# Overlapping the memory transposes with the last input-projection panel, with PSUM banks swapped for the input projections and earlier staging for attention

A Trainium2 kernel in raw Bass, reviewed for correctness before it was run.

## The reference

~~~python
import math
import jax, jax.numpy as jnp
from jax import lax
import numpy as np
D_MODEL = 2048
BATCH = 1
SEQ = 256
DEPTH = 1
MEM_LEN = 256
MEM_HEADS = 4
MEM_HEAD_DIM = D_MODEL // MEM_HEADS
BLOCK_Q = 128
SB_HEADS = 8
SB_HEAD_DIM = D_MODEL // 16
SB_WIDTH = SB_HEADS * SB_HEAD_DIM
DIFF_HEADS = 8
DIFF_V_DIM = D_MODEL // 16
DIFF_QK_DIM = DIFF_V_DIM // 2
DIFF_Q_WIDTH = DIFF_HEADS * 2 * DIFF_QK_DIM
DIFF_WIDTH = DIFF_HEADS * DIFF_V_DIM
MIX_WIDTH = SB_WIDTH + DIFF_WIDTH
IN_SPLITS = (SB_WIDTH, SB_WIDTH, SB_WIDTH, DIFF_Q_WIDTH, DIFF_Q_WIDTH, DIFF_WIDTH)
IN_WIDTH = sum(IN_SPLITS)
ROPE_DIM = DIFF_QK_DIM // 4
ROPE_THETA = 500000.0
PEER_HEADS = 8
N_KEYS = 128
N_EXPERTS = N_KEYS * N_KEYS
PEER_TOPK = 16
PEER_QUERY_DIM = 256
PEER_HALF = PEER_QUERY_DIM // 2
PEER_TOKEN_BLOCK = 128
LN_EPS = 1e-5
RMS_EPS = 1e-6
DEEPNORM_ALPHA = (2 * DEPTH) ** 0.25
DEEPNORM_BETA = (8 * DEPTH) ** -0.25
kernel_name = "hybrid_stickbreak_diffattn_peer_deepnorm"
def layer_norm(x, g, b):
    xf = x.astype(jnp.float32)
    mu = jnp.mean(xf, axis=-1, keepdims=True)
    var = jnp.mean(jnp.square(xf - mu), axis=-1, keepdims=True)
    return ((xf - mu) * lax.rsqrt(var + LN_EPS) * g.astype(jnp.float32)
            + b.astype(jnp.float32)).astype(x.dtype)
def rms_norm(x, g):
    xf = x.astype(jnp.float32)
    xf = xf * lax.rsqrt(jnp.mean(jnp.square(xf), axis=-1, keepdims=True) + RMS_EPS)
    return (xf * g.astype(jnp.float32)).astype(x.dtype)
def rope_partial(t, positions):
    half = ROPE_DIM // 2
    inv_freq = jnp.power(ROPE_THETA, -jnp.arange(half, dtype=jnp.float32) * 2.0 / ROPE_DIM)
    ang = positions.astype(jnp.float32)[:, None] * inv_freq[None, :]
    cos = jnp.cos(ang).astype(t.dtype)
    sin = jnp.sin(ang).astype(t.dtype)
    t1 = t[..., :half]
    t2 = t[..., half:ROPE_DIM]
    rest = t[..., ROPE_DIM:]
    return jnp.concatenate([t1 * cos - t2 * sin, t2 * cos + t1 * sin, rest], axis=-1)
def to_query_blocks(t):
    b, h, s, d = t.shape
    return t.reshape(b, h, s // BLOCK_Q, BLOCK_Q, d).transpose(2, 0, 1, 3, 4)
def from_query_blocks(o):
    nb, b, h, q, d = o.shape
    return o.transpose(1, 0, 3, 2, 4).reshape(b, nb * q, h, d)
def stick_breaking_attention(q, k, v):
    s_len, d = q.shape[2], q.shape[3]
    scale = 1.0 / math.sqrt(d)
    key_pos = jnp.arange(s_len)
    starts = jnp.arange(s_len // BLOCK_Q) * BLOCK_Q
    def block(args):
        qb, start = args
        z = jnp.einsum('bhqd,bhkd->bhqk', qb, k).astype(jnp.float32) * scale
        q_pos = start + jnp.arange(BLOCK_Q)
        before = key_pos[None, :] < q_pos[:, None]
        log_beta = jax.nn.log_sigmoid(z)
        log_keep = jnp.where(before, jax.nn.log_sigmoid(-z), 0.0)
        log_stick = lax.cumsum(log_keep, axis=3, reverse=True) - log_keep
        w = jnp.where(before, jnp.exp(log_beta + log_stick), 0.0)
        return jnp.einsum('bhqk,bhkd->bhqd', w.astype(v.dtype), v)
    return from_query_blocks(lax.map(block, (to_query_blocks(q), starts)))
def differential_attention(q1, k1, q2, k2, v, lam):
    s_len = q1.shape[2]
    scale = 1.0 / math.sqrt(DIFF_QK_DIM)
    key_pos = jnp.arange(s_len)
    starts = jnp.arange(s_len // BLOCK_Q) * BLOCK_Q
    def block(args):
        q1b, q2b, start = args
        q_pos = start + jnp.arange(BLOCK_Q)
        causal = key_pos[None, :] <= q_pos[:, None]
        s1 = jnp.einsum('bhqd,bhkd->bhqk', q1b, k1).astype(jnp.float32) * scale
        s2 = jnp.einsum('bhqd,bhkd->bhqk', q2b, k2).astype(jnp.float32) * scale
        p1 = jax.nn.softmax(jnp.where(causal, s1, -jnp.inf), axis=-1)
        p2 = jax.nn.softmax(jnp.where(causal, s2, -jnp.inf), axis=-1)
        w = p1 - lam * p2
        return jnp.einsum('bhqk,bhkd->bhqd', w.astype(v.dtype), v)
    out = lax.map(block, (to_query_blocks(q1), to_query_blocks(q2), starts))
    return from_query_blocks(out)
def hybrid_mixer(x, positions, w_in, sb_norm_gain, df_lambda, df_subln_gain, w_o, lambda_init):
    b, s, _ = x.shape
    proj = x @ w_in
    offsets = list(np.cumsum(IN_SPLITS)[:-1])
    sb_q, sb_k, sb_v, df_q, df_k, df_v = jnp.split(proj, offsets, axis=-1)
    def heads(t, h, d):
        return t.reshape(b, s, h, d).transpose(0, 2, 1, 3)
    sb_o = stick_breaking_attention(heads(sb_q, SB_HEADS, SB_HEAD_DIM),
                                    heads(sb_k, SB_HEADS, SB_HEAD_DIM),
                                    heads(sb_v, SB_HEADS, SB_HEAD_DIM))
    sb_o = rms_norm(sb_o, sb_norm_gain)
    dq = df_q.reshape(b, s, DIFF_HEADS, 2, DIFF_QK_DIM).transpose(3, 0, 2, 1, 4)
    dk = df_k.reshape(b, s, DIFF_HEADS, 2, DIFF_QK_DIM).transpose(3, 0, 2, 1, 4)
    q1, q2 = rope_partial(dq[0], positions), rope_partial(dq[1], positions)
    k1, k2 = rope_partial(dk[0], positions), rope_partial(dk[1], positions)
    lf = df_lambda.astype(jnp.float32)
    lam = (jnp.exp(jnp.sum(lf[0] * lf[1])) - jnp.exp(jnp.sum(lf[2] * lf[3]))
           + lambda_init)
    df_o = differential_attention(q1, k1, q2, k2, heads(df_v, DIFF_HEADS, DIFF_V_DIM), lam)
    df_o = rms_norm(df_o, df_subln_gain) * (1.0 - lambda_init)
    mixed = jnp.concatenate([sb_o.reshape(b, s, SB_WIDTH),
                             df_o.reshape(b, s, DIFF_WIDTH)], axis=-1)
    return mixed @ w_o
def memory_cross_attention(x, mem, w_mq, w_mkv, w_mo):
    b, s, _ = x.shape
    m = mem.shape[1]
    q = (x @ w_mq).reshape(b, s, MEM_HEADS, MEM_HEAD_DIM)
    kv = (mem @ w_mkv).reshape(b, m, 2, MEM_HEADS, MEM_HEAD_DIM)
    k, v = kv[:, :, 0], kv[:, :, 1]
    scores = jnp.einsum('bshd,bmhd->bhsm', q, k).astype(jnp.float32) / math.sqrt(MEM_HEAD_DIM)
    p = jax.nn.softmax(scores, axis=-1)
    o = jnp.einsum('bhsm,bmhd->bshd', p.astype(v.dtype), v).reshape(b, s, D_MODEL)
    return o @ w_mo
def peer_ffn(x, w_pq, sub_keys, expert_u, expert_v):
    b, s, d = x.shape
    q = (x @ w_pq).reshape(b, s, PEER_HEADS, 2, PEER_HALF)
    s1 = jnp.einsum('bshd,nd->bshn', q[..., 0, :], sub_keys[0]).astype(jnp.float32)
    s2 = jnp.einsum('bshd,nd->bshn', q[..., 1, :], sub_keys[1]).astype(jnp.float32)
    v1, i1 = lax.top_k(s1, PEER_TOPK)
    v2, i2 = lax.top_k(s2, PEER_TOPK)
    cand = (v1[..., :, None] + v2[..., None, :]).reshape(b, s, PEER_HEADS, PEER_TOPK * PEER_TOPK)
    cand_idx = (i1[..., :, None] * N_KEYS + i2[..., None, :]).reshape(
        b, s, PEER_HEADS, PEER_TOPK * PEER_TOPK)
    top, pos = lax.top_k(cand, PEER_TOPK)
    idx = jnp.take_along_axis(cand_idx, pos, axis=-1)
    g = jax.nn.softmax(top, axis=-1)
    n_blk = (b * s) // PEER_TOKEN_BLOCK
    xb = x.reshape(n_blk, PEER_TOKEN_BLOCK, d)
    ib = idx.reshape(n_blk, PEER_TOKEN_BLOCK, PEER_HEADS, PEER_TOPK)
    gb = g.reshape(n_blk, PEER_TOKEN_BLOCK, PEER_HEADS, PEER_TOPK)
    def block(args):
        xt, it, gt = args
        u = jnp.take(expert_u, it, axis=0)
        h = jnp.einsum('chkd,cd->chk', u, xt).astype(jnp.float32)
        a = gt * jax.nn.gelu(h, approximate=False)
        vv = jnp.take(expert_v, it, axis=0)
        return jnp.einsum('chk,chkd->cd', a.astype(x.dtype), vv)
    return lax.map(block, (xb, ib, gb)).reshape(b, s, d)
def setup_inputs(seed: int = 0) -> dict:
    key = jax.random.key(seed)
    ks = jax.random.split(key, 24)
    f32 = jnp.float32
    beta = DEEPNORM_BETA
    nrm = lambda k, shape: jax.random.normal(k, shape, dtype=f32)
    col_scale = jnp.concatenate([jnp.ones((2 * SB_WIDTH,), f32), beta * jnp.ones((SB_WIDTH,), f32),
                                 jnp.ones((2 * DIFF_Q_WIDTH,), f32), beta * jnp.ones((DIFF_WIDTH,), f32)])
    mkv_scale = jnp.concatenate([jnp.ones((D_MODEL,), f32), beta * jnp.ones((D_MODEL,), f32)])
    return {
        "x": nrm(ks[0], (BATCH, SEQ, D_MODEL)),
        "mem": nrm(ks[1], (BATCH, MEM_LEN, D_MODEL)),
        "w_in": nrm(ks[2], (DEPTH, D_MODEL, IN_WIDTH)) * (D_MODEL ** -0.5) * col_scale,
        "sb_norm_gain": 1.0 + 0.02 * nrm(ks[3], (DEPTH, SB_HEADS, SB_HEAD_DIM)),
        "df_lambda": 0.1 * nrm(ks[4], (DEPTH, 4, DIFF_QK_DIM)),
        "df_subln_gain": 1.0 + 0.02 * nrm(ks[5], (DEPTH, DIFF_V_DIM)),
        "w_o": nrm(ks[6], (DEPTH, MIX_WIDTH, D_MODEL)) * (MIX_WIDTH ** -0.5) * beta,
        "ln1_gain": 1.0 + 0.02 * nrm(ks[7], (DEPTH, D_MODEL)),
        "ln1_bias": 0.02 * nrm(ks[8], (DEPTH, D_MODEL)),
        "w_mq": nrm(ks[9], (DEPTH, D_MODEL, D_MODEL)) * (D_MODEL ** -0.5),
        "w_mkv": nrm(ks[10], (DEPTH, D_MODEL, 2 * D_MODEL)) * (D_MODEL ** -0.5) * mkv_scale,
        "w_mo": nrm(ks[11], (DEPTH, D_MODEL, D_MODEL)) * (D_MODEL ** -0.5) * beta,
        "ln2_gain": 1.0 + 0.02 * nrm(ks[12], (DEPTH, D_MODEL)),
        "ln2_bias": 0.02 * nrm(ks[13], (DEPTH, D_MODEL)),
        "w_pq": nrm(ks[14], (DEPTH, D_MODEL, PEER_HEADS * PEER_QUERY_DIM)) * (D_MODEL ** -0.5),
        "peer_sub_keys": nrm(ks[15], (DEPTH, 2, N_KEYS, PEER_HALF)) * (PEER_HALF ** -0.5),
        "peer_u": nrm(ks[16], (DEPTH, N_EXPERTS, D_MODEL)) * (D_MODEL ** -0.5),
        "peer_v": nrm(ks[17], (DEPTH, N_EXPERTS, D_MODEL)) * beta,
        "ln3_gain": 1.0 + 0.02 * nrm(ks[18], (DEPTH, D_MODEL)),
        "ln3_bias": 0.02 * nrm(ks[19], (DEPTH, D_MODEL)),
    }
def reference(x, mem, w_in, sb_norm_gain, df_lambda, df_subln_gain, w_o, ln1_gain, ln1_bias,
              w_mq, w_mkv, w_mo, ln2_gain, ln2_bias, w_pq, peer_sub_keys, peer_u, peer_v,
              ln3_gain, ln3_bias):
    positions = jnp.arange(x.shape[1])
    for l in range(DEPTH):
        lambda_init = 0.8 - 0.6 * math.exp(-0.3 * l)
        mix = hybrid_mixer(x, positions, w_in[l], sb_norm_gain[l], df_lambda[l],
                           df_subln_gain[l], w_o[l], lambda_init)
        x = layer_norm(DEEPNORM_ALPHA * x + mix, ln1_gain[l], ln1_bias[l])
        xa = memory_cross_attention(x, mem, w_mq[l], w_mkv[l], w_mo[l])
        x = layer_norm(DEEPNORM_ALPHA * x + xa, ln2_gain[l], ln2_bias[l])
        ff = peer_ffn(x, w_pq[l], peer_sub_keys[l], peer_u[l], peer_v[l])
        x = layer_norm(DEEPNORM_ALPHA * x + ff, ln3_gain[l], ln3_bias[l])
    return x
_drawn_inputs = setup_inputs
def setup_inputs(seed=0):
    import zlib
    import numpy as np
    out = dict(_drawn_inputs(seed))
    spreads = {}
    factors = {'df_lambda': 3.234,
     'ln3_gain': 23.036,
     'ln3_bias': 23.541,
     'df_subln_gain': 2.676,
     'sb_norm_gain': 2.927}
    for name, (base, spread) in spreads.items():
        noise = np.random.default_rng([zlib.crc32(name.encode()), seed]).standard_normal(out[name].shape)
        drawn = base * np.exp(spread * noise) if base else spread * noise
        out[name] = __import__('jax').numpy.asarray(drawn.astype(out[name].dtype))
    for name, factor in factors.items():
        out[name] = (out[name] * factor).astype(out[name].dtype)
    return out
~~~

## The kernel before

This version passed the check below.

Parts that the change does not touch are left out, as marked.

~~~python
import math
from collections import namedtuple
from contextlib import ExitStack
import concourse.bass as bass
from concourse import mybir
F32 = mybir.dt.float32
F32R = mybir.dt.float32r
U32 = mybir.dt.uint32
ALU = mybir.AluOpType
ACT = mybir.ActivationFunctionType
AX_X = mybir.AxisListType.X
P = 128
BANK = 512
NEG_BIG = -1.0e30
NEG_MAX = -3.0e38
ROPE_THETA = 500000.0
LAMBDA_INIT = 0.8 - 0.6 * math.exp(-0.3 * 0)
LN_EPS, RMS_EPS = 1e-5, 1e-6
ALPHA = 2.0 ** 0.25
class Steps:
    def __init__(self, eng, sem):
        self.eng, self.sem, self.base, self.n = eng, sem, 0, 0
# ... lines 23 to 33 left out
def layer_program(nc, x, mem, w_in, sb_gain, df_lambda, df_gain, w_o, ln1_g, ln1_b, w_mq, w_mkv,
                  w_mo, ln2_g, ln2_b, w_pq, sub_keys, peer_u, peer_v, ln3_g, ln3_b, rope, out):
    D = x.shape[2]
    NT = x.shape[1] // P
    T = NT * P
    KB = D // P
    SK = 2
    NS = KB // SK
    NP = D // BANK
    SBH, DH = sb_gain.shape[1], sb_gain.shape[2]
    SBW = SBH * DH
    QD = df_lambda.shape[2]
    ROT = rope.shape[1] // 2
    PH = w_pq.shape[2] // (2 * P)
    NKEY = sub_keys.shape[2]
    TOPK = 16
    MH = 4
    MB = KB // MH
    SB_SCALE, DF_SCALE, M_SCALE = DH ** -0.5, QD ** -0.5, (D // MH) ** -0.5
# ... lines 53 to 56 left out
    gates_dram = nc.dram_tensor("gates_scratch", (P * P * T,), F32, kind="Internal").ap()
    x2_dram = nc.dram_tensor("x2_scratch", (P, NT * D), F32, kind="Internal").ap()
    picked_dram = nc.dram_tensor("x2_picked_scratch", (16, D), F32, kind="Internal").ap()
    gates_by_one = gates_dram.rearrange("(e one) -> e one", one=1)
    gates_by_expert = gates_dram.rearrange("(e t) -> e t", t=T)
    with ExitStack() as ctx:
        def sb(name, cols, dt=F32):
            return ctx.enter_context(nc.sbuf_tensor(name, [P, cols], dt))
        def sem(name):
            return ctx.enter_context(nc.semaphore(name))
        RC = NT * D
        RAW, SPLIT = 8, 4
        SC = SK * BANK
        base = -(-nc.sbuf_base // 32) * 32
        TEMPS = 5632
        MASKS = 3 * P + T
# ... lines 73 to 75 left out
        RING = (RAW + 2 * SPLIT) * SC
        HOME = {n: RING + s * RC for s, n in enumerate((2, 4, 6, 0, 1, 3, 5))}
        TA = RING + 7 * RC
# ... lines 79 to 90 left out
        def blocks(r):
            return r[:, :].rearrange("p (k t) -> p k t", k=KB)
        def rows(r):
            return r[:, :].rearrange("p (t n) -> p t n", t=NT)
        def parts(hi, lo):
# ... lines 96 to 115 left out
        UW = KB // 2 * P
        US = 3
        UNITS = 2 * NKEY
        SEARCHES = NT * PH
        EARLY, DENSE = 2, 2
        SPREAD = SEARCHES - EARLY - DENSE
        NATIVE = 6 * DENSE
        PER = 18
        PICKED = 16
        GROUPED = P // PICKED
        ET = T - PICKED
        LINES = 2 * P * PICKED // P
        LINE_FROM, SUM_FROM = 8, 58
        ACTED = SUM_FROM - 6
# ... lines 130 to 137 left out
        E = at("experts", 0, NKEY * ET)
        HALF, QTR = D // 2, D // 4
# ... lines 140 to 171 left out
        HR = ROT // 2
        k_st = ta[:, 0:512]
        df_st = ta[:, 512:1536].rearrange("p (t q c) -> p t q c", t=NT, q=2)
        ZC = 3 * P
# ... lines 176 to 210 left out
        ps = ctx.enter_context(nc.psum_tensor("ps", [P, 8, BANK], F32))
# ... lines 212 to 256 left out
        PS = 2 * NS
        IN_PAIRS = w_in.shape[2] // (2 * BANK)
# ... lines 259 to 263 left out
        BODIES = SBH // 2
        CREDIT = 2
        HELD = 3
        QUERY_LOADS = PQ0 * (PS // RAW)
        block = ctx.enter_context(nc.Block())
        @block.sync
        def _(sp):
# ... lines 271 to 285 left out
            load_pair(w_in, 0, 0, first=True)
            sp.dma_start(mem_in, mem_rows).then_inc(mem_landed, 16)
            with sp.Fori(1, IN_PAIRS) as i:
                load_pair(w_in, i, i)
# ... lines 290 to 301 left out
            load_query_weights(0, range(12))
            sp.wait_ge(x_ready, 2 * NP)
            sp.dma_start(x2_dram, r5[:, :]).then_inc(spilled, 16)
            for c in range(8):
# ... lines 306 to 356 left out
        def _(pe):
            def turn(src, group, nth):
                if nth >= 4:
                    pe.wait_ge(turned_taken, nth - 3)
                for k in (2 * group, 2 * group + 1):
                    for t in range(NT):
                        c = (k % 2) * T + t * P
                        m = nc.tensor.transpose(ps[:, 4 + nth % 4, c:c + P], src[:, t, k * P:(k + 1) * P], ident[:, :])
                m.then_inc(turned, 1)
            def slices(kind, js, pair, acts, par, spare):
                b0 = 2 * par
                for j in js:
                    if j % NS == 0:
                        pe.wait_ge(proj_taken, pair * 2 + j // NS + CREDIT - spare)
                    pe.wait_ge(lo_ready, pair * PS + j + 1)
                    hi, lo = w_hi[j % SPLIT], w_lo[j % SPLIT]
                    for k in range(SK):
                        kk = j % NS * SK + k
                        a_hi, a_lo = acts[0][kk], acts[1][kk]
                        first, last = kk == 0, kk == KB - 1
                        if kind == "rows":
                            for t in range(NT):
                                for n, (a, w) in enumerate(((a_hi, hi), (a_hi, lo), (a_lo, hi))):
                                    m = nc.tensor.matmul(ps[:, b0 + t, :], a[:, t * P:(t + 1) * P],
                                                         w[:, k * BANK:(k + 1) * BANK],
                                                         start=first and n == 0, stop=last and n == 2)
                        else:
                            for nb in range(4):
                                for n, (a, w) in enumerate(((a_hi, hi), (a_lo, hi), (a_hi, lo))):
                                    m = nc.tensor.matmul(ps[:, b0 + nb // 2, (nb % 2) * T:(nb % 2 + 1) * T],
                                                         w[:, k * BANK + nb * P:k * BANK + (nb + 1) * P], a,
                                                         start=first and nb % 2 == 0 and n == 0,
                                                         stop=last and nb % 2 == 1 and n == 2,
                                                         skip_group_check=True)
                    m.then_inc(w_used, 1)
            def panel(kind, s, pair, acts, flip=0):
                slices(kind, range(s * NS, (s + 1) * NS), pair, acts, s ^ flip, 1)
            def section(kind, first_pair, pairs, acts, flip=0):
                with pe.Fori(first_pair, first_pair + pairs) as pair:
                    for s in range(2):
                        panel(kind, s, pair, acts, flip)
            def rest_of_pair(pair, acts):
                slices("cols", range(4, NS), pair, acts, 0, 1)
                panel("cols", 1, pair, acts)
            pe.wait_ge(consts_ready, 1)
            def turn_x(q):
                pe.wait_ge(x_landed[q], 16)
                for g in (2 * q, 2 * q + 1):
                    turn(x_in, g, g)
            turn_x(0)
            for j in range(NS):
                pe.wait_ge(turned_taken, j + 1)
                slices("cols", [j], 0, xT, 0, 1)
                if j in (0, 2, 4):
                    turn_x(j // 2 + 1)
            panel("cols", 1, 0, xT)
            section("cols", 1, 1, xT)
            section("rows", 2, 4, xT)
            pe.wait_ge(mem_landed, 16)
            for g in range(8):
                turn(mem_in, g, 8 + g)
            pe.wait_ge(turned_taken, 16)
            def attention_body(b, kind):
                pair = b + MKV0
                pe.wait_ge(k_staged, b + 1)
                pe.wait_ge(oT_copied, b * 2 - 1 + CREDIT)
                for hh in range(2):
                    q0 = (b * 2 + hh) * T
                    nc.tensor.matmul(ps[:, 2 + hh, 0:T], k_st[:, hh * T:hh * T + P], r1[:, bass.ds(q0, T)],
                                     start=True, stop=True)
                    nc.tensor.matmul(ps[:, 2 + hh, T:ZC], k_st[:, hh * T + P:(hh + 1) * T], r1[:, bass.ds(q0 + P, P)],
                                     start=True, stop=True).then_inc(z_ready, 1)
                pe.wait_ge(df_staged, b + 1)
                pe.wait_ge(pT_copied, b * 2 + CREDIT)
                for hh in range(2):
                    for q in range(2):
                        for t in range(NT):
                            m = nc.tensor.transpose(ps[:, 4 + hh, (q * NT + t) * P:(q * NT + t + 1) * P],
                                                    df_st[:, t, q, hh * P:(hh + 1) * P], ident[:, :])
                    m.then_inc(dfT_ready, 1)
                slices(kind, range(0, 4), pair, memT, 0, 0)
                pe.wait_ge(dfT_copied, b * 2 + 2)
                pe.wait_ge(o_normed, b * 2 + CREDIT)
                pe.wait_ge(oT_copied, b * 2 + CREDIT)
                for hh in range(2):
                    for st in range(2):
                        q = dfT[hh][st * QD:(st + 1) * QD, :]
                        nc.tensor.matmul(ps[:, 4 + st, hh * T:(hh + 1) * T], q[:, P:2 * P], q[:, T:2 * T],
                                         start=True, stop=True)
                        m = nc.tensor.matmul(ps[:, 6 + st, hh * P:(hh + 1) * P], q[:, 0:P], q[:, T:T + P],
                                             start=True, stop=True)
                m.then_inc(s_ready, 1)
                for hh in range(2):
                    pe.wait_ge(sp_ready, b * 2 + hh + 1)
                    nc.tensor.matmul(ps[:, 2 + hh, 0:ZC], neg_after[:, :], sp_z[hh], start=True, stop=False,
                                     skip_group_check=True)
                    nc.tensor.matmul(ps[:, 2 + hh, P:T], neg_ones[:, :], sp_z[hh][:, T:ZC], start=False, stop=True,
                                     skip_group_check=True).then_inc(stick_ready, 1)
                slices(kind, range(4, 8), pair, memT, 0, 0)
                for hh in range(2):
                    pe.wait_ge(w_ready, b * 2 + hh + 1)
# ... lines 458 to 465 left out
                for hh in range(2):
# ... lines 467 to 469 left out
                    m.then_inc(pT_ready, 1)
                slices(kind, range(8, 12), pair, memT, 0, 0)
                for hh in range(2):
                    pe.wait_ge(pT_copied, b * 2 + hh + 1 + CREDIT)
                    v0 = (b * 2 + hh) * DH + SBW
                    nc.tensor.matmul(ps[:, 6, hh * T:hh * T + P], pT[hh][:, 0:P], r2[:, bass.ds(v0, DH)],
# ... lines 476 to 480 left out
                m.then_inc(do_ready, 1)
                pe.wait_ge(o_normed, b * 2 + 1 + CREDIT)
                for c in range(4):
                    m = nc.tensor.transpose(ps[:, 2, c * P:(c + 1) * P], sb_n[:, c, :], ident[:, :])
                m.then_inc(oT_ready, 1)
                slices(kind, range(12, 15), pair, memT, 0, 0)
                pe.wait_ge(o_normed, b * 2 + 2 + CREDIT)
                for c in range(4):
                    m = nc.tensor.transpose(ps[:, 7, c * P:(c + 1) * P], df_n[:, c, :], ident[:, :])
# ... lines 490 to 493 left out
            with pe.Fori(BODIES // 2, BODIES) as b:
                attention_body(b, "rows")
            pe.wait_ge(oT_copied, 2 * BODIES + CREDIT)
            section("rows", WO0, NP // 2, mixedT, flip=1)
            def turn_norm(src, nth, first_chunk, pair, acts, chunks):
                for g in range(8):
# ... lines 500 to 502 left out
                    if g in (3, 7):
                        pe.wait_ge(turned_lo_ready, nth - 16 + g // 2 + 1)
                        slices("cols", range(g // 2 - 1, g // 2 + 1), pair, acts, 0, 1)
                pe.wait_ge(turned_taken, nth + 8)
                pe.wait_ge(turned_lo_ready, nth - 8)
            turn_norm(x1, 16, 0, MQ0, x1T, 2)
            rest_of_pair(MQ0, x1T)
            section("cols", MQ0 + 1, NP // 2 - 1, x1T)
            pe.wait_ge(proj_taken, 2 * MO0 + CREDIT)
            for h in range(MH):
                for t in range(NT):
# ... lines 514 to 543 left out
            def key_products(pair, s):
                pe.wait_ge(proj_taken, pair * 2 + s + 1 + CREDIT)
                pe.wait_ge(ks_copied, pair * 2 + s - 2 * PQ0 + CREDIT - 1)
                for t in range(NT):
                    for n in range(4):
# ... lines 549 to 636 left out
        def _(act):
# ... lines 638 to 642 left out
            act.dma_start(dfg[:, :], df_gain[0].partition_broadcast(P)).then_inc(small_landed, 16)
            act.sem_inc(proj_taken, CREDIT)
            act.sem_inc(ks_copied, CREDIT)
            act.sem_inc(oT_copied, CREDIT)
            act.sem_inc(gelu_ready, HELD)
            act.sem_inc(pT_copied, CREDIT)
            def copy_turned(dst, nth, groups):
                for g in groups:
                    act.wait_ge(turned, nth + g + 1)
                    nc.scalar.activation(dst[:, g * 2 * T:(g + 1) * 2 * T], ps[:, 4 + (nth + g) % 4, :],
                                         ACT.Copy).then_inc(turned_hi, 1)
            def copy_turned_whole(dst, nth, whole_of):
                for g in range(8):
# ... lines 656 to 660 left out
                    nc.scalar.activation(whole_of[g % len(whole_of)], ps[:, 4 + g % 4, :], ACT.Copy)\
                        .then_inc(turned_taken, 1)
            def split_hi(pair, js, start=False):
                for j in js:
                    nth = pair * (PS // RAW) + j // RAW + 1
# ... lines 666 to 669 left out
                    if not start:
                        act.wait_ge(w_used, pair * PS + (j + 1 - SPLIT))
                    nc.scalar.activation(w_hi[j % SPLIT], raw[j % RAW], ACT.Copy).then_inc(hi_ready, 1)
            def take(kind, dst, col, pair, s, b0):
                act.wait_ge(w_used, pair * PS + (s + 1) * NS)
                if kind == "rows":
                    nc.scalar.activation(dst[:, :, bass.ds(col, BANK)], ps[:, b0:b0 + 2, :],
                                         ACT.Copy).then_inc(proj_taken, 1)
                else:
                    nc.scalar.activation(dst[:, bass.ds(col, 2 * BANK)], bank(b0, 2), ACT.Copy).then_inc(proj_taken, 1)
            def split_pair(pair, take_panel=lambda s: None):
                for s in range(2):
                    split_hi(pair, range(4 + 8 * s, 11 + 8 * s))
                    take_panel(s)
                    split_hi(pair, [11 + 8 * s])
            def section(kind, dst, first_pair, pairs, width=BANK):
                with act.Fori(0, pairs) as i:
                    split_pair(i + first_pair,
                               lambda s: take(kind, dst, (i * 2 + s) * width, i + first_pair, s, 2 * s))
            copy_turned(p0, 0, range(2))
            split_hi(0, range(2), start=True)
            copy_turned(p0, 0, range(2, 4))
            split_hi(0, range(2, 4), start=True)
            split_hi(0, [4])
            copy_turned(p0, 0, range(4, 6))
            split_hi(0, range(5, 7))
            copy_turned(p0, 0, range(6, 8))
            split_hi(0, [7])
            act.wait_ge(roped, 1)
            nc.scalar.activation(lam_e, lam_s, ACT.Exp).then_inc(roped, 1)
            for pair in range(2):
                for s in range(2):
                    split_hi(pair, range(4 + 8 * s if pair + s else 8, 11 + 8 * s))
                    take("cols", r1, (2 * pair + s) * 2 * BANK, pair, s, 2 * s)
                    split_hi(pair, [11 + 8 * s])
            section("rows", sb_v, 2, 1)
            section("rows", df_qk, 3, 2)
            section("rows", df_v, 5, 1)
            copy_turned(p0, 8, range(8))
            def attention_body(b, kind):
                for hh in range(2):
                    act.wait_ge(dfT_ready, b * 2 + hh + 1)
                    nc.scalar.activation(dfT[hh], ps[:, 4 + hh, :], ACT.Copy).then_inc(dfT_copied, 1)
                pair = b + MKV0
                for hh in range(2):
                    act.wait_ge(z_ready, b * 2 + hh + 1)
                    for dst, src, func, scale in ((e_z[hh], ps[:, 2 + hh, 0:ZC], ACT.Copy, SB_SCALE),
                                                  (sp_z[hh], e_z[hh], ACT.Abs, 1.0), (sp_z[hh], sp_z[hh], ACT.Exp, -1.0)):
                        steps.did(nc.scalar.activation(dst, src, func, scale=scale))
                        steps.wait()
                    nc.scalar.activation(sp_z[hh], sp_z[hh], ACT.Ln, bias=1.0).then_inc(e_ready, 1)
                    split_hi(pair, (4 + 2 * hh, 5 + 2 * hh))
                act.wait_ge(smax_ready, b + 1)
                for hh in range(2):
                    for st in range(2):
                        n = 2 * hh + st
                        nc.scalar.activation(s_t0[:, n, :], s_t0[:, n, :], ACT.Exp, bias=nmx[:, n:n + 1],
# ... lines 727 to 731 left out
                for hh in range(2):
                    act.wait_ge(wexp_in, b * 2 + hh + 1)
                    nc.scalar.activation(sp_z[hh], e_z[hh], ACT.Exp).then_inc(wexp_out, 1)
                dst, width = (r5, 2 * BANK) if kind == "cols" else (mv, BANK)
                i = b if kind == "cols" else b - BODIES // 2
                split_hi(pair, range(8, 11))
                take(kind, dst, i * 2 * width, pair, 0, 0)
                split_hi(pair, [11])
                act.wait_ge(o_ready, b + 1)
                for c in range(4):
# ... lines 742 to 744 left out
                for hh in range(2):
                    act.wait_ge(pT_ready, b * 2 + hh + 1)
                    nc.scalar.activation(pT[hh], ps[:, 4 + hh, 0:ZC], ACT.Copy).then_inc(pT_copied, 1)
                split_hi(pair, range(12, 16))
                act.wait_ge(do_ready, b + 1)
                for c in range(4):
                    m = nc.scalar.activation(s_t1[c // 2][:, 1, (c % 2) * P:(c % 2 + 1) * P], ps[:, 6, c * P:(c + 1) * P], ACT.Square,
                                             accum_out=dss[:, c:c + 1])
                m.then_inc(ss_ready, 1)
                act.wait_ge(oT_ready, b * 2 + 1)
                nc.scalar.activation(p1[:, bass.ds(b * 2 * T, 2 * T)], ps[:, 2, :], ACT.Copy).then_inc(oT_hi, 1)
                split_hi(pair, range(16, 19))
                act.wait_ge(oT_ready, b * 2 + 2)
                nc.scalar.activation(p1[:, bass.ds(b * 2 * T + SBH * T, 2 * T)], ps[:, 7, :],
                                     ACT.Copy).then_inc(oT_hi, 1)
                take(kind, dst, i * 2 * width + width, pair, 1, 0)
                split_hi(pair, [19])
            act.preload_act_table_set("natural_log_exp_and_others")
            for first, kind in ((0, "cols"), (BODIES // 2, "rows")):
                with act.Fori(first, first + BODIES // 2) as b:
                    steps.enter(b - first if first else b, 6)
                    attention_body(b, kind)
                steps.leave(BODIES // 2)
            with act.Fori(WO0, WO0 + NP // 2) as pair:
                split_pair(pair)
            copy_turned_whole(p1, 16, whole)
            section("cols", r0, MQ0, NP // 2, 2 * BANK)
            for h in range(MH):
                act.wait_ge(cmax_ready, h + 1)
                for t in range(NT):
                    n = 2 * h + t
                    m = nc.scalar.activation(c_p[:, h, t, :], ps[:, 4 + h, t * T:(t + 1) * T], ACT.Exp,
                                             bias=nmx[:, n:n + 1], scale=M_SCALE, accum_out=dsum[:, n:n + 1])
                m.then_inc(cp_ready, 1)
            for h in range(MH):
                act.wait_ge(cT_ready, h + 1)
                nc.scalar.activation(c_pT[:, h, :, :], ps[:, h, :].rearrange("p (m q) -> p m q", m=NT),
                                     ACT.Copy).then_inc(cT_copied, 1)
            for g in range(KB // 2):
                act.wait_ge(co_ready, g + 1)
                nc.scalar.activation(p1[:, g * 2 * T:(g + 1) * 2 * T], ps[:, 4 + g % 4, :], ACT.Copy)\
                    .then_inc(co_hi, 1)
            for pair in range(MO0, MO0 + NP // 2):
                split_pair(pair)
            act.wait_ge(keysT_ready, 1)
            nc.scalar.activation(keysT[:, :], ps[:, 7, 0:2 * NKEY], ACT.Copy).then_inc(keysT_copied, 1)
            copy_turned_whole(p1, 24, [xw[:, g * 2 * T:(g + 1) * 2 * T] for g in range(8)])
            def copy_scores(n, tk, panels=NP):
                act.wait_ge(ks_copied, panels + CREDIT)
                nc.scalar.activation(tk.sc, r6[:, bass.ds(n * 2 * NKEY, 2 * NKEY)], ACT.Copy).then_inc(sc_ready, 1)
            def gate_exps(n, tk):
# ... lines 796 to 799 left out
            def gate_shares(n, tk):
                act.wait_ge(gexp_ready, n + 1)
                act.wait_ge(gsum_ready, n + 1)
                nc.scalar.activation(gate_all[:, bass.ds(n * TOPK, TOPK)], tk.top, ACT.Copy, scale=tk.gsum).then_inc(gate_ready, 1)
            for i in range(NP // 2):
                def take_scores(s):
                    act.wait_ge(ks_ready, i * 2 + s + 1)
                    nc.scalar.activation(key_scores[:, :, bass.ds((i * 2 + s) * BANK, BANK)],
                                         ps[:, 4 + 2 * s:6 + 2 * s, :], ACT.Copy).then_inc(ks_copied, 1)
                def take_queries(s):
                    act.wait_ge(w_used, (PQ0 + i) * PS + (s + 1) * NS)
                    if s == 0:
                        act.wait_ge(ks_copied, i * 2 + CREDIT)
                    nc.scalar.activation(pq_st[s].rearrange("p b t -> p (b t)"), bank(2 * s, 2),
                                         ACT.Copy).then_inc(proj_taken, 1)
                if i == 0:
                    split_hi(PQ0, range(4, 11))
                    take_queries(0)
                    split_hi(PQ0, [11])
                    take_scores(0)
                    copy_scores(0, tk_first, 1)
# ... lines 821 to 884 left out
            def v_part(i, pair, b, q, first=False):
# ... lines 886 to 889 left out
                nc.scalar.activation(v_hi[q], v_raw[2 * b + q // 2][:, q % 2 * QTR:(q % 2 + 1) * QTR],
                                     ACT.Copy).then_inc(v_hi_ready, 1)
            def v_parts(pair, b, last=False):
                i = pair * 2 + b
                for q in range(4):
# ... lines 895 to 918 left out
        def _(pool):
            steps = Steps(pool, pool_step)
            pool.sem_inc(o_normed, CREDIT)
            for dst, v in ((ident, 0.0), (before, 1.0), (neg_after, -1.0), (neg_ones, -1.0), (causal, 0.0)):
                steps.did(pool.memset(dst[:, :], v))
# ... lines 924 to 939 left out
            ZW = 2048
# ... lines 941 to 947 left out
            def power(src, dst, nth):
                pool.wait_ge(ms_ready, nth)
                nc.gpsimd.tensor_tensor(dst, src, nhalf, ALU.pow).then_inc(rms_ready, 1)
            def attention_body(b):
                pool.wait_ge(z_ready, b * 2 + 2)
                pool.wait_ge(dfT_ready, b * 2 + 2)
                stage(b + 1)
                powers(b)
            def stage(b):
                nc.gpsimd.tensor_copy(k_st, r1[:, bass.ds(b * 2 * T + SBH * T, 2 * T)]).then_inc(k_staged, 1)
                src = df_qk.rearrange("p t (q c) -> p t q c", q=2)[:, :, :, bass.ds(b * 2 * P, 2 * P)]
                for t in range(NT):
                    m = nc.gpsimd.tensor_copy(df_st[:, t], src[:, t])
                m.then_inc(df_staged, 1)
            def powers(b):
                power(ss, rs, b * 2 + 1)
                power(dss, drs, b * 2 + 2)
            pool.wait_ge(zeroed, P * T // ZW * 16)
            pool.wait_ge(proj_taken, 2 * MKV0 + CREDIT)
            pool.wait_ge(roped, 3)
            stage(0)
            with pool.Fori(0, BODIES - 1) as b:
                attention_body(b)
            powers(BODIES - 1)
            pool.wait_ge(w_used, WO0 * PS)
            pool.dma_start(z1, x_rows).then_inc(z_landed, 16)
            for n, (g, b) in enumerate(((ln1_g, ln1_b), (ln2_g, ln2_b))):
                if n:
                    pool.wait_ge(x_ready, 4 * n)
                pool.dma_start(gain_b, g[0].partition_broadcast(P)).then_inc(gb_landed, 16)
                if n == 0:
                    pool.dma_start(bias_b, b[0].partition_broadcast(P)).then_inc(gb_landed, 16)
                else:
                    for c in range(8):
                        src = b[0].rearrange("(c k s) -> c k s", c=8, s=32)[c]
                        pool.dma_start(by_mixed(bias_b)[:, c // 4, :, c % 4], src.partition_broadcast(P)).then_inc(gb_landed, 16)
                pool.wait_ge(var_ready, n + 1)
                nc.gpsimd.tensor_tensor(rstd, veps, nhalf[:, 0:NT], ALU.pow).then_inc(rstd_ready, 1)
                for g in range(8):
                    hi, lo = [r[:, g * 2 * T:(g + 1) * 2 * T] for r in (p1, p3)]
                    pool.wait_ge(turned_hi, (n + 2) * 8 + g + 1)
                    pool.wait_ge(turned_taken, (n + 2) * 8 + g + 1)
                    src = xw[:, g * 2 * T:(g + 1) * 2 * T] if n else whole[g % 4]
                    nc.gpsimd.tensor_tensor(lo, src, hi.bitcast(F32), ALU.subtract).then_inc(turned_lo_ready, 1)
# ... lines 992 to 995 left out
            def carry_wait():
                pool.sem_inc(waited, 1)
            pool.wait_ge(ks_ready, NP)
            pool.memset(fold, 0.0).then_inc(fold_set, 1)
            pool.wait_ge(fold_set, 1)
# ... lines 1001 to 1049 left out
        def _(dve):
            steps = Steps(dve, dve_step)
            def chain(ins):
                steps.did(ins)
                steps.wait()
            def turned_lo(dst, nth, groups):
                for g in groups:
                    hi, lo = [r[:, g * 2 * T:(g + 1) * 2 * T] for r in dst]
                    dve.wait_ge(turned_hi, nth + g + 1)
                    nc.vector.tensor_tensor(lo, ps[:, 4 + (nth + g) % 4, :], hi.bitcast(F32),
                                            ALU.subtract).then_inc(turned_taken, 1)
            def split_lo(pair, js):
                for j in js:
                    dve.wait_ge(hi_ready, pair * PS + j + 1)
                    nc.vector.tensor_tensor(w_lo[j % SPLIT], raw[j % RAW], w_hi[j % SPLIT].bitcast(F32),
                                            ALU.subtract).then_inc(lo_ready, 1)
            turned_lo((p0, p4), 0, range(2))
            split_lo(0, range(2))
            turned_lo((p0, p4), 0, range(2, 4))
            split_lo(0, range(2, 5))
            turned_lo((p0, p4), 0, range(4, 6))
            split_lo(0, range(5, 7))
            turned_lo((p0, p4), 0, range(6, 8))
            split_lo(0, [7])
            dve.wait_ge(small_landed, 64)
            for n in range(2):
# ... lines 1076 to 1084 left out
            steps.did(nc.vector.tensor_scalar(neg_lam, neg_lam, -LAMBDA_INIT, None, ALU.add))
            split_lo(0, range(8, 20))
            with dve.Fori(1, IN_PAIRS - 1) as pair:
                split_lo(pair, range(4, 20))
            split_lo(IN_PAIRS - 1, range(4, 8))
            dve.wait_ge(proj_taken, 10 + CREDIT)
            heads = 2 * SBW // QD
            both = ta[:, 0:heads * ROT].rearrange("p (h c) -> p h c", h=heads)
            cross = ta[:, heads * ROT:2 * heads * ROT].rearrange("p (h c) -> p h c", h=heads)
            for t in range(NT):
                part = df_qk[:, t].rearrange("p (h c) -> p h c", c=QD)[:, :, 0:ROT]
                cos_t = cos2[:, t:t + 1, :].to_broadcast([P, heads, ROT])
                sin_t = sin2[:, t:t + 1, :].to_broadcast([P, heads, ROT])
                steps.did(nc.vector.tensor_tensor(both, part, cos_t, ALU.mult))
                steps.did(nc.vector.tensor_tensor(cross[:, :, 0:HR], part[:, :, HR:ROT], sin_t[:, :, 0:HR], ALU.mult))
                steps.did(nc.vector.tensor_tensor(cross[:, :, HR:ROT], part[:, :, 0:HR], sin_t[:, :, HR:ROT], ALU.mult))
                steps.wait()
                steps.did(nc.vector.tensor_tensor(part, both, cross, ALU.add))
                steps.wait()
            dve.sem_inc(roped, 1)
            split_lo(IN_PAIRS - 1, range(8, 20))
            turned_lo((p0, p4), 8, range(8))
            diag_of = lambda a: a.rearrange("p (b c) -> p b c", b=3)[:, 0:3:2, :]
            before2 = before[:, :].unsqueeze(1).to_broadcast([P, 2, P])
            def rms_norm(b, nth, src_bank, sums, root, gain_of, dst):
                dve.wait_ge(ss_ready, nth)
                nc.vector.tensor_scalar(sums, sums, 1.0 / DH, RMS_EPS, ALU.mult, ALU.add).then_inc(ms_ready, 1)
                dve.wait_ge(rms_ready, nth)
                for c in range(4):
                    m = nc.vector.scalar_tensor_tensor(out=dst[:, c, :], in0=ps[:, src_bank, c * P:(c + 1) * P],
                                                       scalar=root[:, c:c + 1], in1=gain_of(c // 2),
                                                       op0=ALU.mult, op1=ALU.mult)
                m.then_inc(o_normed, 1)
            def attention_body(b):
                pair = b + MKV0
                for hh in range(2):
                    dve.wait_ge(e_ready, b * 2 + hh + 1)
                    chain(nc.vector.scalar_tensor_tensor(out=sp_z[hh], in0=e_z[hh], scalar=0.0, in1=sp_z[hh],
                                                         op0=ALU.max, op1=ALU.add))
                    chain(nc.vector.tensor_tensor(e_z[hh], e_z[hh], sp_z[hh], ALU.subtract))
                    nc.vector.tensor_tensor(diag_of(sp_z[hh]), diag_of(sp_z[hh]), before2, ALU.mult)\
                        .then_inc(sp_ready, 1)
                    split_lo(pair, (4 + 2 * hh, 5 + 2 * hh))
                dve.wait_ge(s_ready, b + 1)
                for st in range(2):
# ... lines 1130 to 1179 left out
            steps.leave(BODIES)
            def residual(z, x_old, first_pair):
                with dve.Fori(0, NP // 2) as i:
                    steps.enter(i, 2)
                    for s in range(2):
                        q = i * 2 + s
                        cols = bass.ds(q * BANK, BANK)
                        split_lo(i + first_pair, range(4 + 8 * s, 11 + 8 * s))
                        dve.wait_ge(w_used, (i + first_pair) * PS + (s + 1) * NS)
                        nc.vector.scalar_tensor_tensor(out=z[:, :, cols], in0=x_old[:, :, cols], scalar=ALPHA,
                                                       in1=ps[:, 2 - 2 * s:4 - 2 * s, :], op0=ALU.mult,
                                                       op1=ALU.add).then_inc(proj_taken, 1)
                        split_lo(i + first_pair, [11 + 8 * s])
                        dve.wait_ge(proj_taken, i * 2 + (2 * first_pair + s + 1 + CREDIT))
                        for t in range(NT):
                            m = nc.vector.bn_stats(small[:, bass.ds(q * 6 + (65 + t * NP * 6), 6)], z[:, t, cols])
# ... lines 1196 to 1315 left out
            GROUPS = 13
# ... lines 1317 to 1329 left out
            for m in range(DENSE):
# ... lines 1331 to 1339 left out
                search(m + EARLY, tk_first, turn_between)
            def turn_and_lo(k, m, order=lambda: None):
                u = NATIVE + US + k
                turn_unit(m * PER + u, u % US, m * (PER // US) + (u // US + 1))
                order()
                unit_lo(m * PER + (u - 1), (u - 1) % US)
            def spread_search(m, tk):
                for k in range(PER - 15):
                    turn_and_lo(k, m)
                turn_and_lo(PER - 15, m, lambda: dve.wait_ge(sc_ready, m + (EARLY + DENSE + 1)))
                search(m + (EARLY + DENSE), tk, lambda k: turn_and_lo(PER - 15 + k, m, steps.wait))
            with dve.Fori(0, SPREAD) as m:
                steps.enter(m, GROUPS)
# ... lines 1353 to 1367 left out
            def scale(i, b):
                dve.wait_ge(g_landed[b], i // 2 * 16 + 16 if isinstance(i, int) else i * 8 + (16 - 8 * b))
                now = E[:, bass.ds(i * ET, ET)]
                nc.vector.tensor_tensor(now, now, g_ring[b][:, 0:ET], ALU.mult).then_inc(e_scaled, 1)
            def rests(i, b, between=lambda q: None, last=False):
                dve.wait_ge(e_hi_ready, i + 1)
                nc.vector.tensor_tensor(e_lo[b][:, 0:ET], E[:, bass.ds(i * ET, ET)], e_hi[b][:, 0:ET].bitcast(F32), ALU.subtract)\
# ... lines 1375 to 1429 left out
            for t in range(NT):
# ... lines 1431 to 1434 left out
                for q in range(NP + 1):
# ... lines 1436 to 1438 left out
                    if q > 0:
                        steps.wait(but=int(q < NP))
                        steps.did(nc.vector.bn_stats(stats[:, t, q - 1, :], y_out[:, t, chunk[q - 1]]))
                steps.wait()
# ... lines 1443 to 1454 left out
_INS = ["x", "mem", "w_in", "sb_norm_gain", "df_lambda", "df_subln_gain", "w_o", "ln1_gain", "ln1_bias",
# ... lines 1456 to 1464 left out
def kernel(**inputs):
# ... lines 1466 to 1472 left out
    args = [nc.dram_tensor(n, a.shape, mybir.dt.from_np(a.dtype), kind="ExternalInput").ap()
            for n, a in arrays.items()]
    out = nc.dram_tensor("out_dram", (1, tokens, width), F32, kind="ExternalOutput").ap()
# ... lines 1476 to 1478 left out
~~~

## The change

The transposes of `mem` used to run alone between the input projection and the first attention body. This version interleaves them with the slices of the last input panel, writing each transposed group over the part of `xT` that the panel has just finished with. The input panels swap PSUM bank pairs so that the last one lands in banks 0 and 1. Banks 2 and 3 are then free early, and the first body's score matmuls and diff-attention transposes can start before the last evacuations are done. Pool stages the first body's keys and queries one pair earlier, and the ACT and DVE streams are reordered to match.

~~~diff
--- before.py
+++ after.py
@@ -405,22 +405,26 @@
                     turn(x_in, g, g)
             turn_x(0)
             for j in range(NS):
                 pe.wait_ge(turned_taken, j + 1)
-                slices("cols", [j], 0, xT, 0, 1)
+                slices("cols", [j], 0, xT, 1, 1)
                 if j in (0, 2, 4):
                     turn_x(j // 2 + 1)
-            panel("cols", 1, 0, xT)
-            section("cols", 1, 1, xT)
-            section("rows", 2, 4, xT)
+            panel("cols", 1, 0, xT, flip=1)
+            section("cols", 1, 1, xT, flip=1)
+            section("rows", 2, IN_PAIRS - 3, xT, flip=1)
+            panel("rows", 0, IN_PAIRS - 1, xT, flip=1)
             pe.wait_ge(mem_landed, 16)
-            for g in range(8):
-                turn(mem_in, g, 8 + g)
-            pe.wait_ge(turned_taken, 16)
+            for j in range(NS):
+                slices("rows", [NS + j], IN_PAIRS - 1, xT, 0, 1)
+                if j > 0:
+                    turn(mem_in, j - 1, 8 + j - 1)
+            turn(mem_in, 7, 15)
             def attention_body(b, kind):
                 pair = b + MKV0
                 pe.wait_ge(k_staged, b + 1)
                 pe.wait_ge(oT_copied, b * 2 - 1 + CREDIT)
+                pe.wait_ge(proj_taken, 2 * MKV0 - 1 + CREDIT)
                 for hh in range(2):
                     q0 = (b * 2 + hh) * T
                     nc.tensor.matmul(ps[:, 2 + hh, 0:T], k_st[:, hh * T:hh * T + P], r1[:, bass.ds(q0, T)],
                                      start=True, stop=True)
@@ -433,8 +437,9 @@
                         for t in range(NT):
                             m = nc.tensor.transpose(ps[:, 4 + hh, (q * NT + t) * P:(q * NT + t + 1) * P],
                                                     df_st[:, t, q, hh * P:(hh + 1) * P], ident[:, :])
                     m.then_inc(dfT_ready, 1)
+                pe.wait_ge(turned_taken, 16)
                 slices(kind, range(0, 4), pair, memT, 0, 0)
                 pe.wait_ge(dfT_copied, b * 2 + 2)
                 pe.wait_ge(o_normed, b * 2 + CREDIT)
                 pe.wait_ge(oT_copied, b * 2 + CREDIT)
@@ -684,9 +689,9 @@
                     split_hi(pair, [11 + 8 * s])
             def section(kind, dst, first_pair, pairs, width=BANK):
                 with act.Fori(0, pairs) as i:
                     split_pair(i + first_pair,
-                               lambda s: take(kind, dst, (i * 2 + s) * width, i + first_pair, s, 2 * s))
+                               lambda s: take(kind, dst, (i * 2 + s) * width, i + first_pair, s, 2 - 2 * s))
             copy_turned(p0, 0, range(2))
             split_hi(0, range(2), start=True)
             copy_turned(p0, 0, range(2, 4))
             split_hi(0, range(2, 4), start=True)
@@ -699,14 +704,24 @@
             nc.scalar.activation(lam_e, lam_s, ACT.Exp).then_inc(roped, 1)
             for pair in range(2):
                 for s in range(2):
                     split_hi(pair, range(4 + 8 * s if pair + s else 8, 11 + 8 * s))
-                    take("cols", r1, (2 * pair + s) * 2 * BANK, pair, s, 2 * s)
+                    take("cols", r1, (2 * pair + s) * 2 * BANK, pair, s, 2 - 2 * s)
                     split_hi(pair, [11 + 8 * s])
             section("rows", sb_v, 2, 1)
             section("rows", df_qk, 3, 2)
-            section("rows", df_v, 5, 1)
-            copy_turned(p0, 8, range(8))
+            last = IN_PAIRS - 1
+            split_hi(last, range(4, 11))
+            take("rows", df_v, 0, last, 0, 2)
+            split_hi(last, range(11, 14))
+            for g in range(6):
+                copy_turned(p0, 8, [g])
+                if g < 5:
+                    split_hi(last, [14 + g])
+            copy_turned(p0, 8, [6])
+            take("rows", df_v, BANK, last, 1, 0)
+            copy_turned(p0, 8, [7])
+            split_hi(last, [19])
             def attention_body(b, kind):
                 for hh in range(2):
                     act.wait_ge(dfT_ready, b * 2 + hh + 1)
                     nc.scalar.activation(dfT[hh], ps[:, 4 + hh, :], ACT.Copy).then_inc(dfT_copied, 1)
@@ -767,9 +782,10 @@
                 steps.leave(BODIES // 2)
             with act.Fori(WO0, WO0 + NP // 2) as pair:
                 split_pair(pair)
             copy_turned_whole(p1, 16, whole)
-            section("cols", r0, MQ0, NP // 2, 2 * BANK)
+            for i in range(NP // 2):
+                split_pair(i + MQ0, lambda s: take("cols", r0, (i * 2 + s) * 2 * BANK, i + MQ0, s, 2 * s))
             for h in range(MH):
                 act.wait_ge(cmax_ready, h + 1)
                 for t in range(NT):
                     n = 2 * h + t
@@ -962,9 +978,9 @@
             def powers(b):
                 power(ss, rs, b * 2 + 1)
                 power(dss, drs, b * 2 + 2)
             pool.wait_ge(zeroed, P * T // ZW * 16)
-            pool.wait_ge(proj_taken, 2 * MKV0 + CREDIT)
+            pool.wait_ge(proj_taken, 2 * MKV0 - 2 + CREDIT)
             pool.wait_ge(roped, 3)
             stage(0)
             with pool.Fori(0, BODIES - 1) as b:
                 attention_body(b)
@@ -1101,10 +1117,14 @@
                 steps.wait()
                 steps.did(nc.vector.tensor_tensor(part, both, cross, ALU.add))
                 steps.wait()
             dve.sem_inc(roped, 1)
-            split_lo(IN_PAIRS - 1, range(8, 20))
-            turned_lo((p0, p4), 8, range(8))
+            split_lo(IN_PAIRS - 1, range(8, 14))
+            for g in range(8):
+                turned_lo((p0, p4), 8, [g])
+                if g < 5:
+                    split_lo(IN_PAIRS - 1, [14 + g])
+            split_lo(IN_PAIRS - 1, [19])
             diag_of = lambda a: a.rearrange("p (b c) -> p b c", b=3)[:, 0:3:2, :]
             before2 = before[:, :].unsqueeze(1).to_broadcast([P, 2, P])
             def rms_norm(b, nth, src_bank, sums, root, gain_of, dst):
                 dve.wait_ge(ss_ready, nth)
~~~

## The check

The check is the build for the chip, then a run in the instruction-level simulator with its race detector on. The run must end, and the outputs must be finite and agree with the reference within bounds. The ways it can end:

A. it passes
B. a data race: two accesses to the same memory (SBUF, PSUM or DRAM) that nothing orders, a PSUM bank conflict among them
C. a semaphore race: a wait that different increments can meet, or an increment or clear that is not ordered with a wait and can change what the wait sees
D. deadlock or hang: instructions wait on each other for ever, whether the build finds the cycle, the simulator stops, or the run times out
E. NaN or inf turns up in an output or on the way
F. wrong values: finite, but they differ from the reference by more than the check allows
G. a read of memory that was never written or still holds another tile's data, or an access out of bounds
H. the build refuses the kernel: no space, an operand or instruction that the hardware rules do not allow, or a check of the builder such as low-precision accumulation
I. the chip stops the program with an error

## The review, before the run

Numbers used: `NS`=8, `PS`=16, `IN_PAIRS`=6, `CREDIT`=2. `MKV0`=6 is inferred.

**Bank swap.** PE with `flip=1` puts s=0 in banks 2,3 and s=1 in banks 0,1. ACT now takes from `2 - 2 * s`, and the explicit last pair uses 2 and then 0. These agree for pairs 0 to 5. The MQ projection keeps par = s on PE, and its unrolled ACT loop keeps `2 * s`. Safe.

**`p0`/`p4` overwritten while `xT` is live.** Group g holds k = 2g and 2g+1, which the last panel reads for the final time in slice g. PE issues turn g after slice g+1, and turn 7 after slice 7. ACT writes `p0` only after `turned` reaches 9+g, and DVE writes `p4` after `turned_hi`. Safe.

**Split order and progress.** ACT emits splits 4..19 of pair 5 in order, and DVE does the same, so the counts of `hi_ready` and `lo_ready` keep their meaning.
- Split 14 needs slice 10, and split 18 needs slice 14.
- Turn 12 needs `turned_taken` 9, and turn 15 needs 12.
- Each is supplied by work earlier in the other streams. ACT reaches `copy_turned(p0, 8, [7])` before its attention body. No cycle was found.

**Pool staging.** The wait for 12 on `proj_taken` means ten takes, so q/k and `df_qk` have been evacuated. `roped` at 3 covers the rope and its use of `ta`. Safe.

**Banks 2,3 in body 0.** The new wait is `2 * MKV0 - 1 + CREDIT` = 13, that is eleven takes. This includes panel 10, which held those banks. Safe.

**Banks 0,1 in body 0.** `slices(..., 0, 0)` waits for 14, so panel 11 has been taken. Safe.

**memT.** `pe.wait_ge(turned_taken, 16)` stands before the slices that read it. Safe.

**Banks 4,5 in body 0: the least trusted place.** Turns 8..15 go to bank `4 + nth % 4`. Bank 4 therefore last holds turn 12 (g=4), and bank 5 holds turn 13 (g=5). ACT reads each in `copy_turned`, and DVE reads each in `turned_lo`.

The next PE writes to these banks are the transposes into `ps[:, 4 + hh, (q * NT + t) * P:...]`, which fill both banks completely. Formerly `turned_taken` ≥ 16 came before the whole body. Now it follows these transposes.

What PE has waited for by then in trip b=0:
- `turn(mem_in, 7, 15)` waits for `turned_taken` ≥ 12, which covers turns 0..11 only.
- The last slice waits for `lo_ready` 96, which puts DVE past split 15 and so only past g=1.
- `proj_taken` ≥ 13 is met by `take("rows", df_v, 0, last, 0, 2)`, which ACT issues before any mem copy.
- `k_staged` and `df_staged` come from Pool, which waited for `zeroed`, `proj_taken` 12 and `roped`.
- `pT_copied` ≥ 2 and `oT_copied` ≥ 1 are met by the initial credits.

None of these implies 13 or 14 on `turned_taken`. Nothing orders the ACT and DVE reads of turns 12 and 13 before the PE overwrites of banks 4 and 5. The later wait for 16 protects `memT` and banks 6,7, but comes too late for 4,5.

In ordinary timing the reads probably finish first. ACT copies g=4 and g=5 around PE's slices 14 and 15, and two turns and the score matmuls follow before the overwrite. The values would then be right, but a detector that goes by semaphore order should still report it. The Trainium skill's PSUM page also says that hardware does not arbitrate a same-bank, same-quadrant access by two engines and raises a collision error. A wait for 14 before the dfT transposes would have closed the hole.

**Numerics and shapes.** The arithmetic is unchanged. The `df_v` columns 0 and `BANK` match the old section's offsets.

Chances: A 0.17, B 0.75, C 0.02, D 0.02, E 0.005, F 0.02, G 0.005, H 0.005, I 0.005.

Forecast: B

## The result

The version failed with a data race.

~~~text
PsumBankConflict: PSUM bank conflict (core 0): PE WRITE(ps) and the earlier Activation READ(ps) both use PSUM bank 4, partitions 0-31, and nothing orders them: the earlier instruction is Activation instruction #127 and engine PE is only synchronized with Activation instructions through #125. Two engines may not access one 2048-byte PSUM bank within the same 32-partition quadrant at the same time, reads included and whether or not their bytes overlap (here partitions 0-127 on Activation and 0-127 on PE): the bank is one single-ported RAM per partition and the hardware does not arbitrate. On trn2 the NEFF runs to completion and NRT reports TRAINIUM_NC_ERROR_TYPE_PSUM_COLLISION (NRT_EXEC_COMPLETED_WITH_ERR, code 1004), a colliding read can return corrupted data and a colliding Activation or DVE write is mostly dropped; measured for every pairing of a PE write, an Activation read or write and a DVE read or write in one block, clean across quadrants and across banks. Order the two with a semaphore wait, or put them on different banks. (neuron-cc's scheduler fences such pairs, in a pass concourse does not run; Tile serializes the accesses to each PSUM bank.)
Prior Instruction I-7565 : ACT Activation wait:S[turned]>=13 out=[dt.float32r@parts0_56_set+2048:[[4096, 128], [1, 512]]] in=[dt.float32@ps_set+2048:[[4096, 128], [1, 512]], 0, 1, 0] func=ActivationFunctionType.Copy  update:S[turned_hi]++1
Current Instruction I-2689 :  PE Matmult wait:S[pT_copied]>=R[PE_tmp_2686] out=[dt.float32@ps_set+2048:[[4096, 128], [1, 128]]] in=[dt.float32@ident_set:[[128, 128], [1, 128]], dt.float32@temps_61_set+512:[[5632, 128], [1, 128]]] start_tensor_calc=True stop_tensor_calc=True is_transpose=True tile_size=(128, 128) tile_position=(0, 0) 
~~~

## The repair

A later version passed the same check. Against the failing version:

~~~diff
--- before.py
+++ after.py
@@ -426,18 +426,19 @@
                 pe.wait_ge(proj_taken, 2 * MKV0 - 1 + CREDIT)
                 for hh in range(2):
                     q0 = (b * 2 + hh) * T
                     nc.tensor.matmul(ps[:, 2 + hh, 0:T], k_st[:, hh * T:hh * T + P], r1[:, bass.ds(q0, T)],
                                      start=True, stop=True)
                     nc.tensor.matmul(ps[:, 2 + hh, T:ZC], k_st[:, hh * T + P:(hh + 1) * T], r1[:, bass.ds(q0 + P, P)],
                                      start=True, stop=True).then_inc(z_ready, 1)
                 pe.wait_ge(df_staged, b + 1)
                 pe.wait_ge(pT_copied, b * 2 + CREDIT)
+                pe.wait_ge(turned_taken, 14)
                 for hh in range(2):
                     for q in range(2):
                         for t in range(NT):
                             m = nc.tensor.transpose(ps[:, 4 + hh, (q * NT + t) * P:(q * NT + t + 1) * P],
                                                     df_st[:, t, q, hh * P:(hh + 1) * P], ident[:, :])
                     m.then_inc(dfT_ready, 1)
                 pe.wait_ge(turned_taken, 16)
                 slices(kind, range(0, 4), pair, memT, 0, 0)
                 pe.wait_ge(dfT_copied, b * 2 + 2)
~~~

## Why

**The fault.** The change moves `pe.wait_ge(turned_taken, 16)` from before the whole attention body to just before `slices(kind, range(0, 4), pair, memT, 0, 0)`. The transposes into `ps[:, 4 + hh, ...]` stand above that line. In the first trip they now write banks 4 and 5 while the last `mem` turns in those banks may still be being read.

**Which turns.** `turn` writes bank `4 + nth % 4`. Turns 12 (g=4) and 13 (g=5) are therefore the last in banks 4 and 5. ACT reads each in `copy_turned`. DVE then reads it in `turned_lo`, which waits for `turned_hi` and increments `turned_taken`.

**The tool's pair.**
- The prior instruction waits for `turned` ≥ 13 and writes at offset 2048. In `copy_turned(p0, 8, [g])` the wait is 8+g+1 and the offset is g·2·T = 512g, so both give g=4, the reader of turn 12.
- The current instruction writes `ps` at offset 2048 = 4·512, which is bank 4, and reads `temps` at offset 512, where `df_st` begins. It is the transpose for hh=0, q=0, t=0, carrying the `pT_copied` wait.
- It must belong to trip b=0, since any later trip has already passed the wait for 16 in the trip before.

**Why nothing orders them.** At b=0, before that transpose, PE holds the following.
- `turn(mem_in, 7, 15)` waits for `turned_taken` ≥ 15−3 = 12, which covers turns 0 to 11. Through DVE's wait on `turned_hi` this reaches ACT's copy of g=3.
- `proj_taken` ≥ 2·6−1+2 = 13, with `MKV0` taken as 6, is met by the eleventh take. ACT issues that take before any `mem` copy.
- `pT_copied` ≥ 2 and `oT_copied` ≥ 1 are met by ACT's initial credits, and `lo_ready` 96 in the last slice reaches only DVE's `turned_lo` of g=1.
- `k_staged` and `df_staged` come from Pool, whose wait on `proj_taken` is now for 12. Its waits on `zeroed` and `roped` are unchanged, and the increments of `roped` printed in ACT's and DVE's streams precede their `mem` reads.

In ACT's stream the copy of g=3 is followed by split 17 and then the copy of g=4. That agrees with the message: synchronized through #125, conflict with #127.

**Why the earlier version passed.** PE waited for `turned_taken` 16 before the body. The loosened Pool wait also gave up some order. The twelfth take now follows the copies of g=0 to 6 in ACT's stream. The old Pool threshold of 14 would thus have carried ACT's order to PE through `k_staged`, though not DVE's reads (not run).

**The repair.** It adds one line, `pe.wait_ge(turned_taken, 14)`, before the transposes. Reaching 14 means DVE has finished `turned_lo` for g=4 and g=5. Each of those waited for ACT's copy of the same group. Both readers of both banks are then done before PE writes.

This is a cure: the missing order is supplied. The overlap is kept too, because the score matmuls into banks 2 and 3 still run before the wait. Banks 6 and 7 and `memT` stay under the later wait for 16. The diff has no other changed line, and the bank swap, the split order and the Pool threshold remain in the version that passed.

**Not settled.** The message names one pair. The same hole for DVE's read of bank 4, and for both readers of bank 5, follows from the code but was not reported. The message also does not say whether the two accesses would have overlapped in time.

## On a chip

It could do harm if the accesses overlap in time: the Trainium skill's PSUM page says that two engines on one bank and quadrant at once raise `PSUM_COLLISION` (status 1004), and that colliding reads mostly return wrong data. If PE wrote before ACT or DVE had read turn 12 or 13, the transposed `mem` would also be wrong; that follows from the code. Nothing shown tells whether the timing on a chip would bring them together.

## The review in hindsight

The review was right, on the pair the tool named. The deciding step was to ask what PE had really waited for at b=0 before writing banks 4 and 5, and to put a number on each wait: "`turn(mem_in, 7, 15)` waits for `turned_taken` ≥ 12, which covers turns 0..11 only". It then showed that `proj_taken` ≥ 13 is met by a take issued before any `mem` copy, and that `pT_copied` is met by the initial credits.

It separated what the moved wait still protected (`memT`, banks 6 and 7) from what it no longer did. Its proposed cure, "a wait for 14 before the dfT transposes", is the line of the repair. The remark that the reads "probably finish first" is a guess about timing that no run shown settles, and the review did not rest its forecast on it.

## What to carry to other kernels

When a wait is moved later to gain overlap, list every access between its old place and its new one, and find for each what still orders it after the earlier accesses it conflicts with, readers of the same PSUM bank included. Work the remaining waits out as numbers for the first trip, where initial credits meet some of them without any work having been done. A bank read by two engines is free only when both have read it; an increment on completion of the second reader covers both reads if that reader itself waited for the first to complete. PSUM must be guarded by bank and quadrant, reads included.
